# A change to a kernel

A Trainium2 kernel in Tile. Each change is traced through the code before it is run; then its result is given, and at the end why.

## The inputs

From the reference program:

~~~python
D_MODEL = 1024
BATCH = 1
SEQ = 1024
DEPTH = 1
GRID_W = 64
N_GROUPS = 4
GROUP_W = D_MODEL // N_GROUPS
MIX_W = N_GROUPS * GROUP_W
SSD_HEAD_DIM = 64
SSD_HEADS = GROUP_W // SSD_HEAD_DIM
SSD_BC_GROUPS = 2
SSD_STATE = 128
SSD_CONV = 3
SSD_CHUNK = 128
SSD_XBC = GROUP_W + 2 * SSD_BC_GROUPS * SSD_STATE
SSD_IN = GROUP_W + SSD_XBC + 2 * SSD_HEADS
NA_HEAD_DIM = 64
NA_HEADS = GROUP_W // NA_HEAD_DIM
NA_KH = 8
NA_KW = 16
NA_QB = 16
NA_KSPAN = 32
NA_IN = 3 * GROUP_W
ML_HEAD_DIM = 64
ML_HEADS = GROUP_W // ML_HEAD_DIM
ML_CHUNK = 128
ML_IN = 4 * GROUP_W + 4 * ML_HEADS
HY_CH = GROUP_W
HY_ORDER = 2
HY_CONV = 3
HY_EMB = 33
HY_FFN = 64
HY_SHORT_DECAY_FRAC = 0.3
HY_LONG_DECAY_FRAC = 1.5
HY_DECAY_TARGET = 1e-2
HY_IN = 3 * HY_CH
OFF_NA = SSD_IN
OFF_ML = OFF_NA + NA_IN
OFF_HY = OFF_ML + ML_IN
P_IN = OFF_HY + HY_IN
FFN_HIDDEN = int(math.ceil(8 * D_MODEL / 3 / 256)) * 256
NORM_EPS = 1e-6
kernel_name = "hybrid_parallel_mixer_encoder"
F32 = jnp.float32
~~~

## The kernel

This version passes the check below. Parts that the changes do not touch are left out, as marked.

~~~python
import math
from contextlib import ExitStack, nullcontext
import numpy as np
import concourse.bass as bass
import concourse.tile as tile
from concourse import mybir
F32 = mybir.dt.float32
F32R = mybir.dt.float32r
AF = mybir.ActivationFunctionType
ALU = mybir.AluOpType
AX = mybir.AxisListType
PSUM = bass.MemoryType.PSUM
DRAM = bass.MemoryType.DRAM
P = 128
L = 1024
D = 1024
NK = 8
NF = 22
EPS = 1e-6
NEG = -1e30
TWO_PI = 2.0 * math.pi
G_HY, G_SSD, G_NA, G_ML = 0, 6, 14, 20
N_WT = 28
N_GATE = 24
PC_C = 0
PC_MODB = 8
PC_HYW = 40
PC_SSW = 64
PC_MLP = 88
PC_GAIN = 92
PC_N = 100
PR_DTB, PR_ALOG, PR_D, PR_GB = 0, 8, 16, 20
PR_N = 36
_GDH = [d * 4 + g * 2 + h for g in range(2) for d in range(2) for h in range(2)]
def _w_in_columns():
    def blk(a, n):
        return [np.arange(a + i * P, a + (i + 1) * P) for i in range(n)]
    cols = []
    cols += blk(2840, 6)
    cols += blk(768, 2) + blk(512, 2) + blk(256, 2) + blk(0, 2)
    cols += blk(1032, 6)
    cols += blk(1800, 8)
    gate = [np.arange(2824, 2840), 1024 + np.array(_GDH)]
    return cols, np.concatenate(gate)
# ... lines 45 to 107 left out
NA_ROWS = [(0, 8), (0, 11), (4, 11), (8, 8)]
NA_KIND = [0, 1, 1, 2]
NA_NR = [8, 11, 8]
NA_CH = [[3, 3, 2], [3, 3, 3, 2], [3, 3, 2]]
NA_W = 440
# ... lines 113 to 183 left out
def _dump(K, dump):
    nc, ext, names = dump
    for n in names:
        t = getattr(K, n)
        ext[n] = nc.dram_tensor("dbg_" + n, t.shape, F32, kind="ExternalOutput").ap()
        nc.sync.dma_start(ext[n], t)
class Net:
    def __init__(self, nc, tc, d, out):
        self.nc, self.tc, self.d, self.out = nc, tc, d, out
        self.n = 0
    def first(self):
        return self.tc.high_priority(offset=2000)
    def split(self, hi, lo, src, hi_eng="act", lo_eng="dve"):
        nc = self.nc
        if hi_eng == "act":
            nc.scalar.copy(hi, src)
        elif hi_eng == "dve":
            nc.vector.tensor_copy(hi, src)
        else:
            nc.gpsimd.tensor_copy(hi, src)
        e = nc.vector if lo_eng == "dve" else nc.gpsimd
        e.tensor_tensor(lo, src, hi.bitcast(F32), op=ALU.subtract)
    def rsqrt(self, pool, ss, shape, n, tag, r=None):
        nc = self.nc
        v = pool.tile(shape, F32, tag=tag + "v", name=tag + "v")
        if r is None:
            r = pool.tile(shape, F32, tag=tag + "r", name=tag + "r")
        t = pool.tile(shape, F32, tag=tag + "t", name=tag + "t")
        nc.vector.tensor_scalar(v, ss, 1.0 / n, EPS, op0=ALU.mult, op1=ALU.add)
        nc.scalar.sqrt(t, v)
        nc.vector.reciprocal(r, t)
        nc.vector.tensor_tensor(t, r, r, op=ALU.mult)
        nc.vector.tensor_tensor(t, t, v, op=ALU.mult)
        nc.vector.tensor_scalar(t, t, -0.5, 1.5, op0=ALU.mult, op1=ALU.add)
        nc.vector.tensor_tensor(r, r, t, op=ALU.mult)
        return r
class Tags:
    def __init__(self, pool, **bufs):
        self.pool, self.bufs = pool, bufs
    def tile(self, shape, dt, tag, name=None, bufs=None):
        return self.pool.tile(shape, dt, tag=tag, name=name or tag, bufs=bufs or self.bufs.get(tag, 1))
class Slots:
    def __init__(self, *pools):
        self.at = [(p, i) for p, n in pools for i in range(n)]
        self.n = {}
    def tile(self, shape, dt, slots, name):
        if not isinstance(slots, int):
            n = self.n[slots] = self.n.get(slots, -1) + 1
            slots = slots[n % len(slots)]
        pool, i = self.at[slots]
        return pool.tile(shape, dt, tag=f"r{i}", name=name)
W_RAW, W_HI, W_LO = (8, 9, 10), (11, 12, 13), (14, 15, 16)
def build(nc, tc, d, out, dbg=None, dump=None):
    K = Net(nc, tc, d, out)
    with ExitStack() as es:
        def pool(name, stack=es, **kw):
            if "space" not in kw:
                kw["reuse_waits"] = "tile"
            return stack.enter_context(tc.tile_pool(name=name, bufs=1, **kw))
        def psum(name, stack, **bufs):
            return Tags(stack.enter_context(tc.tile_pool(name=name, bufs=1, space=PSUM, reuse_waits="tile")), **bufs)
        K.dp = pool("dr", space=DRAM)
        cp = K.cp = pool("cst")
        K.ident = cp.tile([P, P], F32, name="ident")
        nc.sync.dma_start(K.ident, d["c_ident"])
        K.pc = cp.tile([P, PC_N], F32, name="pc")
        nc.sync.dma_start(K.pc, d["pcols"])
        K.pr = cp.tile([P, PR_N], F32, name="pr")
        nc.sync.dma_start(K.pr, d["prows"].broadcast_to([P, PR_N]))
        K.mod1 = cp.tile([P, 16], F32, name="mod1")
        K.mod2 = cp.tile([P, 16], F32, name="mod2")
        K.m2c = cp.tile([P, 16], F32, name="m2c")
        K.cond = cp.tile([P, 8], F32, name="cond")
        K.ones = cp.tile([P, P], F32, name="ones")
        K.gn = cp.tile([P, 8, N_GATE], F32, name="gn")
        K.dta = cp.tile([P, 8, 16], F32, name="dta")
        K.a = cp.tile([P, 8, 8], F32, name="adt")
        K.std = cp.tile([P, 8], F32, name="std")
        cp.tile([P, 16], F32, name="pad")
# ... lines 263 to 265 left out
        K.kspec = [[dp.tile([P, 2, 256], F32, name=f"kspec{o}_{k}") for k in range(9)] for o in range(2)]
        K.gates = [[dp.tile([P, 8, P], F32, name=f"gate{o}_{j}") for j in range(2)] for o in range(2)]
        K.ct = dp.tile([2, P, L], F32, name="ct")
        K.bt = dp.tile([2, P, L], F32, name="bt")
        K.bn = dp.tile([P, 8, 256], F32, name="bn")
        K.xsn = dp.tile([P, 8, 256], F32, name="xsn")
        K.zn = dp.tile([P, 8, 256], F32, name="zn")
        K.qt = dp.tile([2, P, 8, P], F32, name="qt")
        K.kt = dp.tile([2, P, L], F32, name="kt")
        K.vn = dp.tile([2, 16, 40, 256], F32, name="vn")
        K.mqk = dp.tile([P, 8, 2, 2, P], F32, name="mqk")
        K.mvk = dp.tile([P, 8, 2, 256], F32, name="mvk")
        K.mon = dp.tile([P, 8, 256], F32, name="mon")
        K.yt = dp.tile([6, P, L], F32, name="yt")
        K.acr = dp.tile([64, P], F32, name="acr")
        K.macc = [dp.tile([P, 512], F32, name=f"macc{n}") for n in range(8)]
        K.gd = dp.tile([2, P, D], F32, name="gd")
        K.xd = [dp.tile([P, D], F32, name=f"xd{n}") for n in range(8)]
        K.ad = [dp.tile([P, L], F32, name=f"ad{n}") for n in range(NF)]
        K.afd = [dp.tile([P, 2, 512], F32, name=f"afd{n}") for n in range(4)]
        K.psd = [dp.tile([P, 2, 512], F32, name=f"psd{n}") for n in range(NF)]
        K.pg = psum("pg", es, g=4)
        right = ExitStack()
        def rpool(name, stack):
            return pool(name, stack, side="right")
# ... lines 291 to 323 left out
        K.x1 = [xr.tile([P, D], F32, name=f"x1_{t}", tag=f"r{t}") for t in range(8)]
        right.close()
        with ExitStack() as e2:
            K.pm = psum("pn", e2, m=4)
            lt = pool("lt", e2)
            rpool("edge", e2).tile([P, 120], F32, name="edge")
            rt = rpool("rt", e2)
            sp = Tags(pool("sm", e2))
            S = Slots((lt, 22), (xr, 8), (rt, 20))
# ... lines 333 to 340 left out
def start(K, hp, sp, between, mid):
    nc, d = K.nc, K.d
    V = nc.vector
    accs, mts = {}, {}
    slots = [f"{t}{k}" for k in range(NK) for t in ("hhi", "hlo")]
    for qs in ((0, 3), (1,), (2,)):
        if qs == (2,):
            between()
        for q in qs:
            accs[q] = sp.tile([P, 512], F32, f"acc{q}")
        for k in range(NK):
            for q in qs:
                acc, c = accs[q], K.cond[:, k:k + 1]
                if k % 2 == 0:
                    mts[q] = hp.tile([P, 2, 512], F32, name="mw", tag=slots.pop(0))
# ... lines 356 to 362 left out
                else:
                    t = acc if k == 0 else sp.tile([P, 512], F32, "pr", bufs=2)
# ... lines 365 to 367 left out
    ss = sp.tile([P, 8], F32, "ss")
    xs = []
    for g in range(4):
        xt = K.wp.tile([P, NK, 288], F32, ("whi", "wlo")[g % 2], name="x").rearrange("p a b -> p (a b)")
        for i in range(2):
# ... lines 373 to 375 left out
            jk = K.so.tile([P, D], F32, "st", name="jk")
            nc.scalar.activation(jk, x, AF.Square, accum_out=ss[:, n:n + 1])
            xs.append(x)
    def norm(h):
        r = K.rsqrt(sp, ss[:, 4 * h:4 * h + 4], [P, 4], D, f"ln{h}")
        for i in range(4):
            V.tensor_scalar_mul(xs[4 * h + i], xs[4 * h + i], r[:, i:i + 1])
    for q in (0, 3, 1, 2):
        ps = K.pm.tile([P, 512], F32, tag="m", name="psm")
        for n in range(4):
            nc.tensor.transpose(ps[:, n * P:(n + 1) * P], accs[q][:, n * P:(n + 1) * P], K.ident)
        mc = sp.tile([P, 2, 2], F32, "mc", bufs=2)
# ... lines 388 to 391 left out
    K.hhi = [hp.tile([P, L], F32R, name=f"hhi{k}", tag=f"hhi{k}") for k in range(NK)]
    K.hlo = [hp.tile([P, L], F32R, name=f"hlo{k}", tag=f"hlo{k}") for k in range(NK)]
    for h in range(2):
        norm(h)
        for k in range(NK):
            ps = K.pg.tile([P, 512], F32, tag="g", name="tps")
            for i in range(4):
                nc.tensor.transpose(ps[:, i * P:(i + 1) * P], xs[h * 4 + i][:, k * P:(k + 1) * P], K.ident)
            t = sp.tile([P, 512], F32, tag="tm") if k % 2 else K.so.tile([P, 512], F32, "st", name="tm")
# ... lines 401 to 405 left out
def w_group(K, n, gate=False, first=True):
    nc = K.nc
    whi, wlo = (K.wp.tile([P, NK, 288 if gate else 256], F32R, t, name=f"{t}{n}") for t in ("whi", "wlo"))
    for j in range(3 if gate else 2):
        w = P if j < 2 else N_GATE
        raw = K.wp.tile([P, NK, w], F32, "raw", name=f"raw{n}")
        nc.sync.dma_start(raw, K.d["w_in"][n + j] if j < 2 else K.d["w_gate"])
        c = slice(j * P, j * P + w)
        with K.first() if first else nullcontext():
            K.split(whi[:, :, c], wlo[:, :, c], raw, "act", "dve")
    return whi, wlo
def gemm_t(K, whi, wlo, j):
    nc = K.nc
    c = slice(j * P, (j + 1) * P)
    pss = []
    for h in range(2):
        t = slice(h * 512, (h + 1) * 512)
        ps = K.pg.tile([P, 512], F32, tag="g", name="gps")
        seq = [(w, x, k) for k in range(NK) for w, x in ((whi, K.hhi), (whi, K.hlo), (wlo, K.hhi))]
        for n, (w, x, k) in enumerate(seq):
            nc.tensor.matmul(ps, lhsT=w[:, k, c], rhs=x[k][:, t], start=n == 0, stop=n == len(seq) - 1)
        pss.append(ps)
    return pss
def gemm_n(K, whi, wlo, i, N=256):
    nc = K.nc
    t = slice(i * P, (i + 1) * P)
    ps = K.pg.tile([P, 512], F32, tag="g", name="gps")[:, :N]
    seq = [(w, x, k) for k in range(NK) for w, x in ((whi, K.hhi), (whi, K.hlo), (wlo, K.hhi))]
    for n, (w, x, k) in enumerate(seq):
        nc.tensor.matmul(ps, lhsT=x[k][:, t], rhs=w[:, k, :N], start=n == 0, stop=n == len(seq) - 1)
    return ps
def conv3(K, pss, acc, pcol):
    nc, pc = K.nc, K.pc
    w0, w1, w2, b = (pc[:, pcol + i:pcol + i + 1] for i in range(4))
    m, a = ALU.mult, ALU.add
    with K.first():
        for h in range(2):
            nc.scalar.activation(acc[:, h * 512:(h + 1) * 512], pss[h], AF.Identity, bias=b, scale=w1)
        for o, s, w in ((acc[:, 1:513], pss[0], w0), (acc[:, 513:1024], pss[1][:, :511], w0),
                        (acc[:, 0:511], pss[0][:, 1:512], w2), (acc[:, 511:1023], pss[1], w2)):
            nc.vector.scalar_tensor_tensor(o, in0=s, scalar=w, in1=o, op0=m, op1=a)
def to_natural(K, acc, dst, j):
    nc = K.nc
    for h in range(2):
        ps = K.pg.tile([P, 512], F32, tag="g", name="nps")
        for i in range(4):
            nc.tensor.transpose(ps[:, i * P:(i + 1) * P], acc[:, (h * 4 + i) * P:(h * 4 + i + 1) * P], K.ident)
        nc.scalar.copy(dst[:, h * 4:h * 4 + 4, j * P:(j + 1) * P], ps.rearrange("p (i c) -> p i c", i=4))
C4, C8, S8 = math.cos(math.pi / 4), math.cos(math.pi / 8), math.sin(math.pi / 8)
def dft16_fwd(K, sp, Z, emit):
    nc = K.nc
    V, G = nc.vector, nc.gpsimd
    A, S, M = ALU.add, ALU.subtract, ALU.mult
    W = Z.shape[2]
    def T(n, tag):
        return sp.tile([P, n, W], F32, tag=tag, name=tag)
    def stt(o, x, s, y, op):
        V.scalar_tensor_tensor(o, in0=x, scalar=s, in1=y, op0=M, op1=op)
# ... lines 464 to 499 left out
    V.tensor_tensor(sm, ab, gd, op=A)
    V.tensor_tensor(df, ab, gd, op=S)
    b1 = T(2, "n2")
    stt(b1, pq, C4, Z[:, 0:5:4], A)
    y1 = T(2, "yk")
    V.tensor_tensor(y1, b1, sm, op=A)
# ... lines 506 to 509 left out
    emit(7, y7)
    b3 = T(2, "n2")
    stt(b3[:, 0], pq[:, 0], -C4, Z[:, 0], A)
    stt(b3[:, 1], pq[:, 1], C4, Z[:, 4], S)
# ... lines 514 to 520 left out
ORDER = (0, 8, 4, 2, 6, 1, 7, 3, 5)
def dft16_inv(K, sp, g, X):
    nc = K.nc
    V, G = nc.vector, nc.gpsimd
    A, S, M = ALU.add, ALU.subtract, ALU.mult
    W = X.shape[2]
    def T(n, tag):
        return sp.tile([P, n, W], F32, tag=tag, name=tag)
    def stt(o, x, s, y, op):
        V.scalar_tensor_tensor(o, in0=x, scalar=s, in1=y, op0=M, op1=op)
    g08 = T(2, "n2")
    V.tensor_tensor(g08[:, 0], g[0][:, 0], g[8][:, 0], op=A)
    V.tensor_tensor(g08[:, 1], g[0][:, 0], g[8][:, 0], op=S)
    a = T(4, "n4")
    V.tensor_tensor(a[:, 0:2], g08, g[4], op=A)
    V.tensor_tensor(a[:, 2:4], g08, g[4], op=S)
    p26, m26 = T(2, "n2"), T(2, "n2")
    V.tensor_tensor(p26, g[2], g[6], op=A)
    V.tensor_tensor(m26, g[2], g[6], op=S)
    vw = T(2, "n2")
    V.tensor_tensor(vw[:, 0], m26[:, 0], p26[:, 1], op=A)
    V.tensor_tensor(vw[:, 1], p26[:, 1], m26[:, 0], op=S)
    E = X
# ... lines 544 to 548 left out
    stt(E[:, 5:8:2], vw, -C4, a[:, 1:4:2], A)
    s17, d17, s35, d35 = (T(2, "n2") for _ in range(4))
    V.tensor_tensor(s17, g[1], g[7], op=A)
    V.tensor_tensor(d17, g[1], g[7], op=S)
    V.tensor_tensor(s35, g[3], g[5], op=A)
    V.tensor_tensor(d35, g[3], g[5], op=S)
    t = T(2, "n2")
    V.tensor_tensor(t[:, 0], s17[:, 0], s35[:, 0], op=A)
    V.tensor_tensor(t[:, 1], d17[:, 1], d35[:, 1], op=S)
    V.tensor_tensor(X[:, 0:5:4], E[:, 0:5:4], t, op=A)
    q = T(2, "n2")
    V.tensor_tensor(q[:, 0], s17[:, 0], s35[:, 0], op=S)
    V.tensor_tensor(q[:, 1], d17[:, 1], d35[:, 1], op=A)
    qq = T(2, "n2")
    V.tensor_tensor(qq[:, 0], q[:, 0], q[:, 1], op=A)
    V.tensor_tensor(qq[:, 1], q[:, 1], q[:, 0], op=S)
    stt(X[:, 2:7:4], qq, C4, E[:, 2:7:4], A)
    ag, bd = T(2, "n2"), T(2, "n2")
    V.tensor_tensor(ag[:, 0], d17[:, 0], s35[:, 1], op=A)
    V.tensor_tensor(ag[:, 1], d17[:, 0], s35[:, 1], op=S)
# ... lines 569 to 574 left out
def sin_layer(K, sp, ps, pcol, o):
    nc, V = K.nc, K.nc.vector
# ... lines 577 to 580 left out
    u = sp.tile([P, 512], F32, "n2", name="su")
    n = sp.tile([P, 512], F32, "n2", name="sn")
# ... lines 583 to 586 left out
        V.scalar_tensor_tensor(u, in0=n, scalar=-c, in1=u, op0=ALU.mult, op1=ALU.add)
    V.tensor_scalar(u, u, 3.1415925, -3.1415925, op0=ALU.min, op1=ALU.max)
    nc.scalar.activation(o, u, AF.Sin)
def hyena_mlp(K, sp):
    nc, d = K.nc, K.d
    ft = sp.tile([33, L], F32, "n4", name="ft")
    nc.sync.dma_start(ft, d["c_feats"])
    w1 = sp.tile([33, 64], F32, "w1")
    nc.sync.dma_start(w1, d["w1"])
    w2 = sp.tile([P, 64], F32, "w2")
    for c in range(2):
        nc.sync.dma_start(w2[64 * c:64 * c + 64], d["w2"])
    ps = K.pm.tile([P, 512], F32, "m", name="fps")
    for c in range(2):
        nc.tensor.matmul(ps[64 * c:64 * c + 64], lhsT=w1, rhs=ft[:, c * 512:(c + 1) * 512], start=True, stop=True)
    h1 = sp.tile([P, 512], F32, "n2", name="h1")
    sin_layer(K, sp, ps, PC_MLP, h1)
    h2 = K.h2 = sp.tile([P, 512], F32, "h2")
    pq = [K.pm.tile([P, 512], F32, "m", name="fps") for _ in range(2)]
    t = sp.tile([P, 512], F32, "n2", name="t2")
    for c in range(2):
        r = slice(64 * c, 64 * c + 64)
        nc.tensor.matmul(pq[c][r], lhsT=w2[r], rhs=h1[r], start=True, stop=True)
        nc.scalar.copy(t[r], pq[c][r])
    sin_layer(K, sp, t, PC_MLP + 2, h2)
def hyena_filters(K, sp):
    nc, d = K.nc, K.d
    V, G = nc.vector, nc.gpsimd
    h2 = K.h2
    for o in range(2):
        w3 = sp.tile([P, 512], F32, "w3")
        for c in range(2):
            nc.sync.dma_start(w3[64 * c:64 * c + 64], d["w3"][:, o * 512:(o + 1) * 512])
        hp = sp.tile([P, 8, 256], F32, "hp")
        hm = sp.tile([P, 8, 256], F32, "hm")
        pn = K.pm.tile([P, 512], F32, "m", name="nps")[:, :256]
        pss = {}
        for j in (0, 4, 1, 5, 2, 6, 3, 7):
            if j < 4:
                for b in (j, j + 4):
                    r = slice(64 * (b // 4), 64 * (b // 4) + 64)
                    pss[b] = K.pm.tile([P, 512], F32, "m", name="fps")
                    nc.tensor.matmul(pss[b], lhsT=h2[r, j * P:(j + 1) * P], rhs=w3[r], start=True, stop=True)
            ps = pss[j]
            dc = sp.tile([P, 1, 256], F32, "n1", name="dc")
            nc.sync.dma_start(dc[:, 0], d["c_decay"][:, j])
            hf = sp.tile([P, 2, 256], F32, "n2", name="hf")
            V.tensor_tensor(hf, ps.rearrange("p (a b) -> p a b", a=2), dc.broadcast_to([P, 2, 256]), op=ALU.mult)
            hff = hf.rearrange("p a b -> p (a b)")
            s1 = sp.tile([P, 512], F32, "n2", name="s1")
            nc.scalar.activation(s1, hff, AF.Square)
            V.tensor_tensor(s1[:, 0:256], s1[:, 0:256], s1[:, 256:512], op=ALU.add)
            nc.tensor.matmul(pn, lhsT=K.ones, rhs=s1[:, 0:256], start=j == 0, stop=j == 7)
            if j == 0:
                G.memset(hf[0:1, 1, :], 0.0)
            V.tensor_tensor(hp[:, j], hf[:, 0], hf[:, 1], op=ALU.add)
            V.tensor_tensor(hm[:, j], hf[:, 0], hf[:, 1], op=ALU.subtract)
        if o == 0:
            yield
        fsc = K.rsqrt(sp, pn, [P, 256], 1.0, "fn")
        skip = sp.tile([P, 256], F32, "skip")
        nc.sync.dma_start(skip, d["skip"][:, 256 * o:256 * o + 256].broadcast_to([P, 256]))
        for q, (src, la, lb) in enumerate(((hp, 0, 1), (hm, 1, 0))):
            def emit(k, y):
                cx = k not in (0, 8)
                tab = sp.tile([P, 2, P], F32, "tab")
                nc.sync.dma_start(tab, d["c_tf"][k][:, 0:3:2] if q == 0 else d["c_tf"][k][:, 0:2])
                ps = K.pm.tile([P, 512], F32, "m", name="kps")[:, :256]
                nc.tensor.matmul(ps, lhsT=tab[:, la], rhs=y[:, 0], start=True, stop=not cx)
                if cx:
                    nc.tensor.matmul(ps, lhsT=tab[:, lb], rhs=y[:, 1], start=False, stop=True)
                ks = sp.tile([P, 256], F32, "ks")
                V.tensor_tensor(ks, ps, fsc, op=ALU.mult)
                if q == 0:
                    V.tensor_tensor(ks, ks, skip, op=ALU.add)
                nc.scalar.dma_start(K.kspec[o][k][:, q], ks)
            dft16_fwd(K, sp, src, emit)
def hyena_conv(K, sp, Z, o):
    nc, d = K.nc, K.d
    V, G = nc.vector, nc.gpsimd
    g = {}
    def emit(k, y):
        cx = k not in (0, 8)
        tab = sp.tile([P, 3, P], F32, tag="tab", name="tab")
        nc.sync.dma_start(tab, d["c_tf"][k])
        tai = sp.tile([P, 3, P], F32, tag="tai", name="tai")
        nc.sync.dma_start(tai, d["c_ti"][k])
        ks = sp.tile([P, 2, 256], F32, tag="ks", name="ks")
        nc.sync.dma_start(ks, K.kspec[o][k])
        ps = K.pm.tile([P, 2, 256], F32, tag="m", name="fps")
        nc.tensor.matmul(ps[:, 0], lhsT=tab[:, 0], rhs=y[:, 0], start=True, stop=not cx)
        if cx:
            nc.tensor.matmul(ps[:, 0], lhsT=tab[:, 2], rhs=y[:, 1], start=False, stop=True)
        nc.tensor.matmul(ps[:, 1], lhsT=tab[:, 1], rhs=y[:, 0], start=True, stop=not cx)
        if cx:
            nc.tensor.matmul(ps[:, 1], lhsT=tab[:, 0], rhs=y[:, 1], start=False, stop=True)
        ta = sp.tile([P, 2, 256], F32, tag="n2", name="ta")
        tb = sp.tile([P, 2, 256], F32, tag="n2", name="tb")
        V.tensor_tensor(ta, ps, ks[:, 0:1].broadcast_to([P, 2, 256]), op=ALU.mult)
        V.tensor_tensor(tb, ps, ks[:, 1:2].broadcast_to([P, 2, 256]), op=ALU.mult)
        rt = sp.tile([P, 2, 256], F32, tag="rt", name="rt")
        V.tensor_tensor(rt[:, 0], ta[:, 0], tb[:, 1], op=ALU.subtract)
        V.tensor_tensor(rt[:, 1], ta[:, 1], tb[:, 0], op=ALU.add)
        ps = K.pm.tile([P, 2, 256], F32, tag="m", name="ips")
        nc.tensor.matmul(ps[:, 0], lhsT=tai[:, 0], rhs=rt[:, 0], start=True, stop=False)
        nc.tensor.matmul(ps[:, 0], lhsT=tai[:, 1], rhs=rt[:, 1], start=False, stop=True)
        gk = sp.tile([P, 2, 256], F32, tag="yk", name="gk")
        if cx:
            nc.tensor.matmul(ps[:, 1], lhsT=tai[:, 0], rhs=rt[:, 1], start=True, stop=False)
            nc.tensor.matmul(ps[:, 1], lhsT=tai[:, 2], rhs=rt[:, 0], start=False, stop=True)
            nc.scalar.copy(gk, ps)
        else:
            nc.scalar.copy(gk[:, 0], ps[:, 0])
        g[k] = gk
    dft16_fwd(K, sp, Z, emit)
    dft16_inv(K, sp, g, Z)
def hyena(K, sp, w0):
    nc = K.nc
    V = nc.vector
    z = sp.tile([P, 8, 256], F32, "z")
    late = Late()
    for n in (1, 2, 0):
        whi, wlo = w0 if n == 1 else w_group(K, G_HY + 2 * n)
        for j in range(2):
            pss = gemm_t(K, whi, wlo, j)
            acc = K.so.tile([P, L], F32, "st", name="acc")
            conv3(K, pss, acc, PC_HYW + 4 * (2 * n + j))
            late.run()
            if n == 0:
# ... lines 716 to 720 left out
    for o in range(2):
        hyena_conv(K, sp, z, o)
        for j in range(2):
            gate = sp.tile([P, 8, P], F32, "gate")
            nc.sync.dma_start(gate, K.gates[o][j])
            V.tensor_tensor(zj[j], zj[j], gate, op=ALU.mult)
    finish_mixer(K, sp, zj, 2, "n2")
class Late:
    def __init__(self):
        self.fn = None
    def add(self, fn, *a):
        self.fn = lambda: fn(*a)
    def run(self):
        if self.fn:
            self.fn()
        self.fn = None
def finish_mixer(K, sp, y, m, tag):
    nc = K.nc
    ss = sp.tile([P, 2, 8], F32, "fss")
    for i in range(8):
        for j in range(2):
            jk = sp.tile([P, P], F32, "jk", bufs=2)
            nc.scalar.activation(jk, y[j][:, i], AF.Square, accum_out=ss[:, j, i:i + 1])
    nc.vector.tensor_tensor(ss[:, 0], ss[:, 0], ss[:, 1], op=ALU.add)
    r = K.rsqrt(sp, ss[:, 0], [P, 8], 256, "fm")
    for j in range(2):
        nc.vector.tensor_tensor(y[j], y[j], r[:, :, None].broadcast_to([P, 8, P]), op=ALU.mult)
        for h in range(2):
            st = sp.tile([P, 512], F32, tag, name="yst")
            ps = K.pm.tile([P, 512], F32, "m", name="yps")
            for i in range(4):
                nc.tensor.transpose(ps[:, i * P:(i + 1) * P], y[j][:, h * 4 + i], K.ident)
            nc.scalar.copy(st, ps)
            nc.scalar.dma_start(K.yt[2 * m + j][:, h * 512:(h + 1) * 512], st)
def _st(K, name, shape=(P, L)):
    return K.so.tile(list(shape), F32, "st", name=name)
def _natural(K, acc, dst, j):
    nt = _st(K, "nt", (P, 8, P))
    to_natural(K, acc, nt, 0)
    K.nc.scalar.dma_start(dst[:, :, j * P:(j + 1) * P], nt)
def _to(K, dst):
    return lambda h, t: K.nc.scalar.dma_start(dst[:, h * 4:h * 4 + 4], t)
def _nat_cols(K, n, fn, dst, gate=False):
    whi, wlo = w_group(K, n, gate)
    for h in range(2):
        t = _st(K, "no", (P, 4, 256))
        for i in range(4):
            ps = gemm_n(K, whi, wlo, h * 4 + i, 256 + N_GATE if gate else 256)
            with K.first():
                fn(t[:, i], ps[:, :256])
            if gate:
                K.nc.scalar.copy(K.gn[:, h * 4 + i], ps[:, 256:])
        dst(h, t)
def _t_cols(K, n, fn):
    whi, wlo = w_group(K, n)
    for j in range(2):
        fn(j, gemm_t(K, whi, wlo, j))
def _plain(K, dst, scale=None):
    nc = K.nc
    def fn(j, pss):
        t = _st(K, "pl")
        for h in range(2):
            o = t[:, h * 512:(h + 1) * 512]
            with K.first():
                nc.scalar.mul(o, pss[h], 1.0 if scale is None else scale)
        o = dst[j]
        nc.scalar.dma_start(o, t if len(o.shape) == 2 else t.rearrange("p (c t) -> p c t", c=8))
        return t
    return fn
# ... lines 790 to 807 left out
def project_na(K):
    nc = K.nc
    def na_q(j, pss):
        t = _st(K, "nq")
        tv = t.rearrange("p (a f r c) -> p a f r c", a=4, f=2, r=4)
        for h in range(2):
            pv = pss[h].rearrange("p (a r f c) -> p a r f c", a=2, r=4, f=2)
            for a in range(2):
                for f in range(2):
                    nc.scalar.mul(tv[:, h * 2 + a, f], pv[:, a, :, f], 0.125)
        nc.scalar.dma_start(K.qt[j], t.rearrange("p (a b) -> p a b", a=8))
# ... lines 819 to 821 left out
    def store(h, t):
        for f in range(2):
            for q in range(2):
                c = q * 64 + f * 24
                nc.scalar.dma_start(vn[f, h, q], t[c:c + 40])
    _nat_cols(K, G_NA + 4, lambda o, i: nc.scalar.copy(o, i), store)
def project_ml(K):
    nc = K.nc
    mq, mk = (_plain(K, [K.mqk[:, :, n, j] for j in range(2)], f) for n, f in ((0, None), (1, 0.125)))
    _t_cols(K, G_ML, mq)
    _t_cols(K, G_ML + 2, lambda j, pss: _natural(K, mk(j, pss), K.mvk[:, :, 1], j))
    _nat_cols(K, G_ML + 4, lambda o, i: nc.scalar.copy(o, i), _to(K, K.mvk[:, :, 0]))
    _nat_cols(K, G_ML + 6, lambda o, i: nc.scalar.activation(o, i, AF.Tanh, scale=0.5), _to(K, K.mon))
def gates(K, sp):
    nc = K.nc
    V, G = nc.vector, nc.gpsimd
    X = K.dta
# ... lines 839 to 842 left out
    e = sp.tile([P, 128], F32, tag="ge")
    s = sp.tile([P, 128], F32, tag="gs")
    s2 = sp.tile([P, 128], F32, tag="gs2")
    q = sp.tile([P, 128], F32, tag="gpoly")
    V.scalar_tensor_tensor(e, in0=Xf, scalar=-1.0, in1=Xf, op0=ALU.mult, op1=ALU.max)
# ... lines 848 to 850 left out
    V.tensor_tensor(s, s, e, op=ALU.mult)
    V.tensor_tensor(s2, s, s, op=ALU.mult)
    V.tensor_scalar_mul(q, s2, 1.0 / 17)
    for c in (15, 13, 11, 9, 7, 5, 3):
        V.scalar_tensor_tensor(q, in0=q, scalar=1.0 / c, in1=s2, op0=ALU.add, op1=ALU.mult)
    V.scalar_tensor_tensor(q, in0=q, scalar=1.0, in1=s, op0=ALU.add, op1=ALU.mult)
    V.tensor_scalar_max(e, Xf, 0.0)
    V.scalar_tensor_tensor(Xf, in0=q, scalar=2.0, in1=e, op0=ALU.mult, op1=ALU.add)
    K.dt = X[:, :, 0:8]
    na = sp.tile([P, 8], F32, tag="na")
# ... lines 861 to 863 left out
def ssd(K, sp):
    nc, d = K.nc, K.d
    V, G = nc.vector, nc.gpsimd
    tri = sp.tile([P, 4, P], F32, "tri")
# ... lines 868 to 870 left out
    def load(src, name):
        t = sp.tile([P, 256], F32, "cb", name=name)
        nc.sync.dma_start(t if len(src.shape) == 2 else t.rearrange("p (g t) -> p g t", g=2), src)
        return t
    ac = sp.tile([P, 2, 8, 2, 2], F32, "sac")
# ... lines 876 to 878 left out
    for n, mats in enumerate(((0, 1), (2, 3), None)):
        ps = K.pm.tile([P, 512], F32, "m", name="eps")[:, :64].rearrange("p (d x) -> p d x", d=2)
# ... lines 881 to 883 left out
        if n == 1:
            acn = sp.tile([P, 8, 2, 4], F32, "sacn")
            for dr in range(2):
                V.tensor_copy(acn[:, :, dr], ps[:, dr].rearrange("p (c q) -> p c q", c=8))
        t = sp.tile([P, 8, 2, 2, 2], F32, f"sex{n}")
# ... lines 889 to 892 left out
    ps = K.pm.tile([P, 512], F32, "m", name="aps")[:64, :P]
    nc.tensor.transpose(ps, acn.rearrange("p c d q -> p (c d q)"), K.ident)
    art = sp.tile([64, P], F32, "sart")
    nc.scalar.copy(art, ps)
    nc.scalar.dma_start(K.acr, art)
    selc = sp.tile([16, 8, P], F32R, "selc")
    nc.gpsimd.dma_start(selc, d["c_selc"])
    low = sp.tile([16, 1], F32, "slow")
    nc.sync.dma_start(low, d["c_low"])
    ar = sp.tile([16, L], F32R, "sar")
    acr = K.acr.rearrange("(c q) t -> c (q t)", c=8)
    for i in range(2):
        arow = sp.tile([16, 512], F32, "sE")
        for j in range(2):
            nc.sync.dma_start(arow[j * 8:(j + 1) * 8], acr[:, i * 512:(i + 1) * 512])
        hi = sp.tile([16, 512], F32R, "sW")
        V.tensor_copy(hi, arow)
        V.scalar_tensor_tensor(ar[:, i * 512:(i + 1) * 512], in0=hi.bitcast(F32), scalar=low, in1=arow, op0=ALU.mult, op1=ALU.add)
    nac = sp.tile([P, 8, 2, 4], F32, "snac")
    V.tensor_scalar_mul(nac, acn, -1.0)
    wdt = sp.tile([P, 8, 2, 2, 2], F32, "swdt")
    V.tensor_tensor(wdt.rearrange("p c g d h -> p c (g d h)"), K.dt, dte.rearrange("p c g d h -> p c (g d h)"), op=ALU.mult)
    pv = sp.tile([P, 8, 2, 2, 2, 64], F32, "spv")
    G.memset(pv[:, 0, :, 0], 0.0)
    G.memset(pv[:, 7, :, 1], 0.0)
    for c in range(8):
        bn, xs = load(K.bn[:, c], "bnc"), load(K.xsn[:, c], "xsc")
        xd = sp.tile([P, 2, 2, 2, 64], F32, "sxd", bufs=2)
# ... lines 921 to 924 left out
        ps = K.pm.tile([P, 512], F32, "m", name="cps").rearrange("p (g x) -> p g x", g=2)
# ... lines 926 to 933 left out
    for i in range(7):
        for dr in range(2):
            c, n = (i, i + 1) if dr == 0 else (7 - i, 6 - i)
            tm = sp.tile([P, 2, 2, 64], F32, "stm")
# ... lines 938 to 943 left out
    for c in range(8):
        cs = slice(c * P, (c + 1) * P)
        C = load(K.ct[:, :, cs].rearrange("g p t -> p g t"), "cc").rearrange("p (g t) -> p g t", g=2)
        B = load(K.bt[:, :, cs].rearrange("g p t -> p g t"), "bc").rearrange("p (g t) -> p g t", g=2)
        xs, zn = load(K.xsn[:, c], "xsc"), load(K.zn[:, c], "znc")
        dm = sp.tile([P, 2, 2, P], F32, "sdm", bufs=2)
# ... lines 950 to 957 left out
        ps = [K.pm.tile([P, 512], F32, "m", name="sps") for _ in range(2)]
        for dr in range(2):
            nc.tensor.matmul(ps[dr], lhsT=selc[:, c], rhs=ar[:, dr * 512:(dr + 1) * 512], start=True, stop=True)
        E = sp.tile([P, 512], F32, "sE")
# ... lines 962 to 966 left out
        V.tensor_tensor(E, E, dm.rearrange(f), op=ALU.mult)
        gd = K.pm.tile([P, 512], F32, "m", name="gps")
# ... lines 969 to 971 left out
        W = sp.tile([P, 4, P], F32, "sW")
# ... lines 973 to 977 left out
        op = K.pm.tile([P, 512], F32, "m", name="ops")
# ... lines 979 to 981 left out
        t1 = sp.tile([P, 8, 64], F32, "st1")
# ... lines 983 to 988 left out
        V.tensor_tensor(yc, yc, dp, op=ALU.add)
# ... lines 990 to 992 left out
        V.tensor_tensor(yc, yc, zn, op=ALU.mult)
    finish_mixer(K, sp, [y[:, :, j * P:(j + 1) * P] for j in range(2)], 0, "sE")
def mlstm_rows(K, sp0, sp):
    nc, d = K.nc, K.d
    V, G = nc.vector, nc.gpsimd
    K.oneh = sp0.tile([P, 2, 512], F32R, "oneh")
    K.sel1 = sp0.tile([P, 2, P], F32R, "sel1")
    K.mlm = sp0.tile([P, 2, 512], F32R, "mlm")
    K.idr = sp0.tile([P, P], F32R, "idr")
# ... lines 1002 to 1005 left out
    selr = sp.tile([P, 2, P], F32, "selr")
    nc.sync.dma_start(selr, d["c_selr"])
    smask = sp.tile([36, L], F32, "smask")
    nc.sync.dma_start(smask, d["c_smask"])
    noneh = K.noneh = sp0.tile([64, 4], F32, "noneh")
    G.memset(noneh, 0.0)
    nc.sync.dma_start(noneh[:36], d["c_noneh"])
    ng = sp.tile([P, 8, P], F32, "ng")
# ... lines 1014 to 1020 left out
    li = sp.tile([64, L], F32, "mli")
    lf = sp.tile([64, L], F32, "mlf")
    for h in range(2):
        ps = K.pm.tile([P, 512], F32, "m", name="rps")
# ... lines 1025 to 1028 left out
    b = sp.tile([64, L], F32, tag="mb")
    M = K.M = sp0.tile([64, L], F32, "mM")
    d0 = sp.tile([36, L], F32, tag="md0")
# ... lines 1032 to 1035 left out
    g = sp.tile([64, L], F32, tag="ng", name="mg")
    V.tensor_tensor(g, li, b, op=ALU.subtract)
# ... lines 1038 to 1041 left out
    mp = sp.tile([64, 8], F32, tag="mmp")
    me = sp.tile([64, 8], F32, tag="mme")
# ... lines 1044 to 1049 left out
    x1 = sp.tile([P, L], F32, tag="md0", name="mx1")
    x2 = sp.tile([64, L], F32, tag="mli", name="mx2")
# ... lines 1052 to 1054 left out
    V.tensor_tensor(x2.rearrange(cv, c=8), g.rearrange(cv, c=8), me[:, :, None].broadcast_to([64, 8, P]), op=ALU.subtract)
    en = K.en = sp0.tile([P, 8, 3, 2, 4], F32, "men")
    for c2 in range(4):
        ps = K.pm.tile([P, 512], F32, tag="m", name="xps").rearrange("p (c x) -> p c x", c=2)
# ... lines 1059 to 1065 left out
    wip = K.wip = sp0.tile([P, 8, 2, 2, 2], F32, "mwip")
    emp = K.emp = sp0.tile([P, 8, 2, 2, 2], F32, "memp")
# ... lines 1068 to 1070 left out
    wi2 = sp.tile([P, 2, 8, 4], F32, tag="mwi2")
    for dr in range(2):
        G.tensor_copy(wi2[:, dr], en[:, :, 0, dr])
    ps = K.pm.tile([P, 512], F32, tag="m", name="dcp")[:, :64].rearrange("p (d x) -> p d x", d=2)
    for dr in range(2):
        nc.tensor.matmul(ps[:, dr], lhsT=selr[:, dr], rhs=wi2[:, dr].rearrange("p c h -> p (c h)"), start=True, stop=True)
    dec = K.dec = sp0.tile([P, 2, 8, 2], F32, "mdec")
# ... lines 1078 to 1081 left out
    gr = K.gr = sp0.tile([P, L], F32R, "mgr")
    nc.scalar.copy(gr[0:64], g)
    V.tensor_tensor(gr[64:128], g, gr[0:64].bitcast(F32), op=ALU.subtract)
def mlstm(K, sp):
    nc, d = K.nc, K.d
    V, G = nc.vector, nc.gpsimd
    en, wip, emp, dec, gr, M, noneh = K.en, K.wip, K.emp, K.dec, K.gr, K.M, K.noneh
    oneh, sel1, mlm, idr = K.oneh, K.sel1, K.mlm, K.idr
    kvs = [sp.tile([P, 2, 4, 65], F32, f"mkv{n}") for n in range(3)]
    for kv in kvs:
        G.memset(kv[:, 0, :, 64:65], 1.0)
    pv = sp.tile([P, 2, 8, 2, 65], F32, "mpv")
    G.memset(pv[:, 0, 0], 0.0)
    G.memset(pv[:, 1, 7], 0.0)
    for c in range(8):
# ... lines 1097 to 1099 left out
        kw = sp.tile([P, 2, 4, 64], F32, "mkw", bufs=2)
        for dr in range(2):
            G.tensor_tensor(kw[:, dr], kn, en[:, c, 2, dr][:, :, None].broadcast_to([P, 4, 64]), op=ALU.mult)
        ps = K.pm.tile([P, 512], F32, "m", name="mcs")[:, :260].rearrange("p (d j e) -> p d j e", d=2, j=2)
# ... lines 1104 to 1117 left out
    y = sp.tile([P, 8, 256], F32, "my")
    for c in range(8):
        cs = slice(c * P, (c + 1) * P)
        qk = sp.tile([P, 2, 2, P], F32, "mqk", bufs=2)
# ... lines 1122 to 1125 left out
        mt = sp.tile([64, 4, P], F32, tag="mmt", bufs=1)
        V.tensor_tensor(mt, M[:, cs][:, None, :].broadcast_to([64, 4, P]), noneh[:, :, None].broadcast_to([64, 4, P]), op=ALU.mult)
        mbd = sp.tile([P, 4, P], F32R, tag="mbd", bufs=2)
        nc.scalar.copy(mbd[0:64], mt)
        V.tensor_tensor(mbd[64:128], mt, mbd[0:64].bitcast(F32), op=ALU.subtract)
        S = []
        for q in range(2):
            ps = K.pm.tile([P, 512], F32, tag="m", name="mS")[:, :256].rearrange("p (j t) -> p j t", j=2)
# ... lines 1134 to 1138 left out
        for dr in range(2):
            ps = K.pm.tile([P, 512], F32, tag="m", name="mD")
# ... lines 1141 to 1143 left out
            sd = sp.tile([P, 4, P], F32, tag="msd", bufs=3)
# ... lines 1145 to 1148 left out
        tt = sp.tile([P, 2, 4, 65], F32, tag="mtt", bufs=2)
        for q in range(2):
            pi = K.pm.tile([P, 512], F32, tag="m", name="mpi")[:, :260].rearrange("p (x e) -> p x e", e=65)
# ... lines 1152 to 1155 left out
            pa = K.pm.tile([P, 512], F32, tag="m", name="mpa")[:, :260].rearrange("p (x e) -> p x e", e=65)
# ... lines 1157 to 1162 left out
        nd = sp.tile([P, 8], F32, tag="mnd", bufs=2)
        V.scalar_tensor_tensor(nd, in0=tv[:, :, 64], scalar=-1.0, in1=tv[:, :, 64], op0=ALU.mult, op1=ALU.max)
        V.tensor_tensor(nd, nd, emp[:, c].rearrange("p q j d -> p (q j d)"), op=ALU.max)
        V.reciprocal(nd, nd)
        hh = sp.tile([P, 2, 2, 2, 64], F32, tag="mhh", bufs=2)
# ... lines 1168 to 1171 left out
    ss = sp.tile([P, 32], F32, "mss")
    for c in range(8):
        sq = sp.tile([P, 256], F32, "msq")
# ... lines 1175 to 1178 left out
    for c in range(8):
        if c % 2 == 0:
            og2 = sp.tile([P, 2, 256], F32, "mkw", name="mog", bufs=2)
# ... lines 1182 to 1186 left out
    for j in range(2):
        for h in range(2):
            st = sp.tile([P, 512], F32, "msd", bufs=3, name="yst")
            ps = K.pm.tile([P, 512], F32, "m", name="yps")
# ... lines 1191 to 1194 left out
def attention(K, sp, S):
    nc, d = K.nc, K.d
    V, G = nc.vector, nc.gpsimd
    qts, kts = [], []
    for j in range(2):
        qt = S.tile([P, 8, P], F32, 30 + j, "nq")
        kt = S.tile([P, L], F32, 32 + j, "nk")
# ... lines 1202 to 1205 left out
    def unit(ti, f, j, vw):
# ... lines 1207 to 1213 left out
        bias = S.tile([P, 2, NA_W], F32, (38, 39), "nb")
        nc.sync.dma_start(bias[:, :, :nk], d["nab"][kind, f, :, 2 * j:2 * j + 2, :nk])
        pss = []
        for q in range(2):
            r = slice(64 * q, 64 * q + 64)
            pb = K.pm.tile([P, 512], F32, "m", name="nS")
            pss.append(pb)
            nc.tensor.matmul(pb[:, :nk], lhsT=qt[r, i], rhs=ktv[r, r0:r0 + nr, f * 24:f * 24 + 40], start=True, stop=True)
        sm = sp.tile([P, 2], F32, "nsm", bufs=2)
        for q in range(2):
            pb = pss[q]
            sp2 = S.tile([P, 512 + NA_W], F32, (44, 45, 46, 47), "nsb")
            sb = sp2[:, 512:]
            mx = sp.tile([P, 1], F32, "nmx", bufs=3)
# ... lines 1228 to 1231 left out
            pt = K.pm.tile([P, 512], F32, "m", name="nT").rearrange("p (n x) -> p n x", n=4)
# ... lines 1233 to 1246 left out
    for a in range(2):
        yp = [S.tile([P, 2, 512], F32R, 42 + j, "ny") for j in range(2)]
        ys = [(y[:, 0], y[:, 1]) for y in yp]
        for ti in (2 * a, 2 * a + 1):
            for f in range(2):
                vw = S.tile([120, 4, 256], F32, (40, 41), "nvw")
# ... lines 1253 to 1258 left out
                if ti == 0 and f == 0:
                    K.g1 = S.tile([P, D], F32, 18, "g1")
                    nc.sync.dma_start(K.g1, K.gd[0])
            ss = sp.tile([P, 2, 2], F32, "fss", bufs=2)
            for j in range(2):
                for f in range(2):
                    jk = sp.tile([P, P], F32, "jk")
# ... lines 1266 to 1269 left out
            for j in range(2):
                ps = K.pm.tile([P, 512], F32, "m", name="yps")[:, :256]
# ... lines 1272 to 1279 left out
        if a == 0:
            yield
            w = load_wo(K, S, 2, lambda n: [S.tile([P, D], F32R, 34 + 2 * n + b, "now") for b in range(2)])
        ss = sp.tile([P, 4], F32, "xss")
        for t in range(4):
            x1 = K.x1[4 * a + t]
            for h in range(2):
                ps = K.pm.tile([P, 512], F32, "m", name="ops")
                out_part(K, ps, ys, w, slice(t * P, (t + 1) * P), h)
                V.tensor_tensor(x1[:, h * 512:(h + 1) * 512], x1[:, h * 512:(h + 1) * 512], ps, op=ALU.add)
            jk = S.tile([P, D], F32, 48, "xjk")
# ... lines 1291 to 1297 left out
def modulation2(K, sp):
    nc, d = K.nc, K.d
    V = nc.vector
    mv = K.mod2
    for n in range(8):
        acc = sp.tile([P, 512], F32, "mxacc", bufs=2)
        for k in range(NK):
            mt = sp.tile([P, 512], F32, "mxw")
# ... lines 1306 to 1313 left out
def modulation2_sums(K, sp):
    nc, d = K.nc, K.d
    V = nc.vector
    mv = K.mod2
    for n in (0, 1, 6, 7, 2, 3, 4, 5):
        acc = sp.tile([P, 512], F32, "mxacc", bufs=2)
        nc.sync.dma_start(acc, K.macc[n])
        if 2 <= n < 6:
            ps = K.pm.tile([P, 512], F32, tag="m", name="m2p")
# ... lines 1323 to 1330 left out
        else:
            m, h = n // 6, n % 2
            hs = slice(h * 512, (h + 1) * 512)
            bb = sp.tile([P, 512], F32, "mxw", name="mxb")
            nc.sync.dma_start(bb, d["modbg"][m:m + 1, hs].broadcast_to([P, 512]))
            ps = K.pm.tile([P, 512], F32, tag="m", name="mgp")
# ... lines 1337 to 1339 left out
def load_wo(K, S, ct, tiles):
    nc, d = K.nc, K.d
    w = []
    for n, c in enumerate((ct, ct + 1)):
        hi, lo = tiles(n)
        raw = S.tile([P, D], F32, W_RAW, "wor")
        nc.sync.dma_start(raw, d["w_out"][c * P:(c + 1) * P])
        nc.vector.scalar_tensor_tensor(raw, in0=raw, scalar=K.pc[:, PC_GAIN + c:PC_GAIN + c + 1], in1=K.g1,
                                       op0=ALU.mult, op1=ALU.mult)
        K.split(hi, lo, raw, "act", "dve")
        w.append((hi, lo))
    return w
def out_part(K, ps, ys, w, ts, h):
    hs = slice(h * 512, (h + 1) * 512)
    seq = [(ys[c][a][:, ts], w[c][b][:, hs]) for c in range(2) for a, b in ((0, 0), (1, 0), (0, 1))]
    for n, (l, r) in enumerate(seq):
        K.nc.tensor.matmul(ps, lhsT=l, rhs=r, start=n == 0, stop=n == 5)
def out_round(K, S, n, ct, first):
    nc = K.nc
    w = load_wo(K, S, ct, lambda i: [S.tile([P, D], F32R, t, "wo" + n) for t, n in ((W_HI, "wh"), (W_LO, "wl"))])
    ys = []
    for j in range(2):
        o = (n % 2) * 4 + 2 * j
        hi = S.tile([P, L], F32R, o, "yh")
        lo = S.tile([P, L], F32R, o + 1, "yl")
        raw = S.tile([P, L], F32, W_RAW, "yr")
# ... lines 1366 to 1368 left out
    for t in range(8):
        if first:
            nc.sync.dma_start(K.x1[t], K.d["x"][t * P:(t + 1) * P, :])
        for h in range(2):
            ps = K.pg.tile([P, 512], F32, "g", name="gps")
# ... lines 1374 to 1376 left out
def ffn(K, sp, S, at):
    nc, d = K.nc, K.d
    V = nc.vector
    H = 512
    def transposed(pool, tag, a, k):
        ps = pool.tile([P, H], F32, tag=tag, name="tps")
        for i in range(4):
            nc.tensor.transpose(ps[:, i * P:(i + 1) * P], K.x1[4 * a + i][:, k * P:(k + 1) * P], K.ident)
        return ps
    def modulated(o, ps, k):
        nc.scalar.activation(o, ps, AF.Identity, bias=K.mod2[:, k:k + 1], scale=K.mod2[:, 8 + k:9 + k])
    def product(ps, w, x, start):
        n = 0
        for a, b in ((0, 0), (0, 1), (1, 0)):
            for k in range(4):
                nc.tensor.matmul(ps, lhsT=w[a][:, k], rhs=x[k][b], start=start and n == 0, stop=n == 11, skip_group_check=not start)
                n += 1
    def pair(t, slots, name):
        hi, lo = (S.tile([P, NK, P], F32R, s, name + n) for s, n in zip(slots, "hl"))
        K.split(hi, lo, t)
        return [(hi[:, c], lo[:, c]) for c in (slice(0, 4), slice(4, 8))]
    def load(src, f, slot):
        t = S.tile([P, NK, P], F32, slot, src)
        nc.sync.dma_start(t, d[src][f])
        return t
    A = {}
    with K.first():
        for q in range(4):
            t = S.tile([P, 2, H], F32, (17, 21), "af")
            for i in range(2):
                k = 2 * q + i
                modulated(t[:, i], transposed(K.pg, "g", 0, k), k)
                hp = S.tile([P, 2, H], F32R, k, "hp")
# ... lines 1410 to 1414 left out
    for j in range(4):
        af = S.tile([P, 2, H], F32, (22, 19), "afr")
# ... lines 1417 to 1419 left out
        t = [S.tile([P, 2, H], F32, s, "as") for s in ((23, 20), 24, 25)]
# ... lines 1421 to 1423 left out
        V.tensor_tensor(S1, a21, a22, op=ALU.add)
# ... lines 1425 to 1427 left out
        for n, x in (("S2", S2), ("S1", S1), ("S3", S3), ("S4", S4), ("22", a22)):
            hl = S.tile([P, 2, H], F32R, slots[n][j], "A" + n)
            K.split(hl[:, 0], hl[:, 1], x)
            A.setdefault(n, []).append((hl[:, 0], hl[:, 1]))
    for f in range(NF):
        with K.first():
            b11, b21 = pair(load("wg", f, W_RAW), (W_HI, W_LO), "wg")
        z = K.pg.tile([P, H], F32, "g", name="Z")
        ps1 = S.tile([P, 2, H], F32, (17, 18, 21), "ps")
# ... lines 1437 to 1441 left out
    def weights(f):
        wg, wu = load("wg", f, (22, 8)), load("wu", f, (24, 9))
        t12 = S.tile([P, NK, P], F32, (26, 10), "t12")
        t4 = S.tile([P, 4, P], F32, (19, 16), "t4")
# ... lines 1446 to 1450 left out
        V.tensor_tensor(B12, B22, B12, op=ALU.subtract)
        w["T3"], w["22"] = pair(wu, ((20, 12), (23, 15)), "T3")
        V.tensor_tensor(t4, B21, t12[:, 4:8], op=ALU.subtract)
        hl = S.tile([P, 2, 4, P], F32R, (25, 13), "t4s")
# ... lines 1455 to 1458 left out
        ws = [weights(0)]
    for f in range(NF):
        ps1 = S.tile([P, 2, H], F32, (27, 0, 1, 2), "psr")
# ... lines 1462 to 1466 left out
        X, Y = (K.pm.tile([P, H], F32, "m", name=n) for n in "XY")
        p1, s1 = ps1[:, 0], ps1[:, 1]
        uv = S.tile([P, 2, H], F32, (3, 4), "uv")
        u, v = uv[:, 0], uv[:, 1]
        product(X, w["T2"], A["S2"], True)
        V.tensor_tensor(u, X, p1, op=ALU.add)
        product(Y, w["T1"], A["S1"], True)
        V.tensor_tensor(v, Y, p1, op=ALU.add)
        product(X, w["T3"], A["S3"], False)
        V.tensor_tensor(v, X, v, op=ALU.add)
        product(Y, w["22"], A["S4"], False)
        V.tensor_tensor(u, Y, u, op=ALU.add)
        a = S.tile([P, L], F32, (5, 6, 7), "a")
        V.tensor_tensor(a[:, 0:H], u, s1, op=ALU.mult)
        product(X, w["T4"], A["22"], False)
        V.tensor_tensor(p1, X, p1, op=ALU.add)
# ... lines 1483 to 1485 left out
    g2 = S.tile([P, D], F32, 0, "g2")
    nc.sync.dma_start(g2, K.gd[1])
    fg = S.tile([P, D], F32, 1, "fg")
    nc.sync.dma_start(fg, d["fing"].broadcast_to([P, D]))
    ss = sp.tile([P, 2, 8], F32, "ss")
    for dh in range(2):
        ds = slice(dh * H, (dh + 1) * H)
        acc = [K.pm.tile([P, H], F32, "m", name="dps") if i < 4 else K.pg.tile([P, H], F32, "g", name="dps") for i in range(8)]
        def part(f2):
            raw = S.tile([P, 2, H], F32, (17, 9, 10, 11), "wdr")
            nc.sync.dma_start(raw, d["wd"].rearrange("(a b p) e -> a p b e", b=2, p=P)[f2, :, :, ds])
            wh = S.tile([P, 2, H], F32R, (18, 12, 13, 14), "wdh")
            wl = S.tile([P, 2, H], F32R, (21, 15, 16, 8), "wdl")
            K.split(wh, wl, raw)
            out = []
            for b in range(2):
                f = 2 * f2 + b
                a = S.tile([P, L], F32, (19, 20, 46, 47, 48, 49), "ar")
                nc.sync.dma_start(a, K.ad[f])
                early = dh == 0 and f < 2
                ah = S.tile([P, L], F32R, 22 + 2 * f if early else (31, 33, 35, 37, 39, 41, 43, 45), "ah")
                al = S.tile([P, L], F32R, 23 + 2 * f if early else (30, 32, 34, 36, 38, 40, 42, 44), "al")
# ... lines 1508 to 1510 left out
        def products(p, i):
            f, ah, al, wh, wl = p
            ts = slice(i * P, (i + 1) * P)
            for n, (x, m) in enumerate(((ah, wh), (al, wh), (ah, wl))):
                nc.tensor.matmul(acc[i], lhsT=x[:, ts], rhs=m, start=f == 0 and n == 0, stop=f == NF - 1 and n == 2)
# ... lines 1516 to 1519 left out
        ps = [p for f2 in range(NF // 2 - 3, NF // 2) for p in part(f2)]
        if dh == 0:
            K.x1 = [S.tile([P, D], F32, 22 + n, f"xn{n}") for n in range(8)]
            for n in range(8):
                nc.sync.dma_start(K.x1[n], K.xd[n])
        for n in range(8):
            for p in ps:
                products(p, n)
            t = S.tile([P, H], F32, (2, 3), "dt")
# ... lines 1529 to 1531 left out
            jk = S.tile([P, H], F32, (4, 5), "jk")
# ... lines 1533 to 1542 left out
def kernel(**inputs):
    import concourse.bacc as bacc
    from concourse.bass_utils import run_bass_kernel_spmd
    nc = bacc.Bacc("TRN2", target_bir_lowering=False, num_devices=1)
    arrays = _prep(inputs)
    d = {n: nc.dram_tensor(n, v.shape, F32, kind="ExternalInput").ap() for n, v in arrays.items()}
    out = nc.dram_tensor("out", (L, D), F32, kind="ExternalOutput").ap()
    with tile.TileContext(nc) as tc:
        build(nc, tc, d, out)
    r = run_bass_kernel_spmd(nc, [arrays], core_ids=[0])
    return r.results[0]["out"].reshape(1, L, D)
~~~

## The check

Each version is built for the chip and then run in the instruction-level simulator with its race detector on. The run must end, and the outputs must be finite and agree with the reference within bounds. A version can fail by a data race, a semaphore race, a deadlock, NaN or inf, wrong values, a read of memory that it has not written, or a refusal by the build. The simulator fills memory that was never written with NaN and refuses most reads of bytes that still belong to an earlier tile. Tile gives a tile its slot at its first write; tiles of one tag take their slots in the order in which the code first writes them, while other ready work may be reordered; a deadlock over slots is found when the kernel is built.

## Change 1, to the kernel above

~~~diff
--- before.py
+++ after.py
@@ -614,11 +614,14 @@
     V, G = nc.vector, nc.gpsimd
     h2 = K.h2
     for o in range(2):
-        w3 = sp.tile([P, 512], F32, "w3")
+        w3 = sp.tile([P, 512], F32, "n2", name="w3")
         for c in range(2):
             nc.sync.dma_start(w3[64 * c:64 * c + 64], d["w3"][:, o * 512:(o + 1) * 512])
-        hp = sp.tile([P, 8, 256], F32, "hp")
-        hm = sp.tile([P, 8, 256], F32, "hm")
+        ws = sp.tile([P, 2, 256], F32, "ws")
+        V.tensor_tensor(ws[:, 0], w3[:, 0:256], w3[:, 256:512], op=ALU.add)
+        V.tensor_tensor(ws[:, 1], w3[:, 0:256], w3[:, 256:512], op=ALU.subtract)
+        h = sp.tile([P, 2, 8, 256], F32, "h")
+        hp, hm = h[:, 0], h[:, 1]
         pn = K.pm.tile([P, 512], F32, "m", name="nps")[:, :256]
         pss = {}
         for j in (0, 4, 1, 5, 2, 6, 3, 7):
@@ -626,26 +629,29 @@
                 for b in (j, j + 4):
                     r = slice(64 * (b // 4), 64 * (b // 4) + 64)
                     pss[b] = K.pm.tile([P, 512], F32, "m", name="fps")
-                    nc.tensor.matmul(pss[b], lhsT=h2[r, j * P:(j + 1) * P], rhs=w3[r], start=True, stop=True)
+                    nc.tensor.matmul(pss[b], lhsT=h2[r, j * P:(j + 1) * P], rhs=ws[r].rearrange("p a b -> p (a b)"),
+                                     start=True, stop=True)
             ps = pss[j]
             dc = sp.tile([P, 1, 256], F32, "n1", name="dc")
             nc.sync.dma_start(dc[:, 0], d["c_decay"][:, j])
-            hf = sp.tile([P, 2, 256], F32, "n2", name="hf")
-            V.tensor_tensor(hf, ps.rearrange("p (a b) -> p a b", a=2), dc.broadcast_to([P, 2, 256]), op=ALU.mult)
-            hff = hf.rearrange("p a b -> p (a b)")
-            s1 = sp.tile([P, 512], F32, "n2", name="s1")
-            nc.scalar.activation(s1, hff, AF.Square)
-            V.tensor_tensor(s1[:, 0:256], s1[:, 0:256], s1[:, 256:512], op=ALU.add)
-            nc.tensor.matmul(pn, lhsT=K.ones, rhs=s1[:, 0:256], start=j == 0, stop=j == 7)
+            V.tensor_tensor(h[:, :, j], ps.rearrange("p (a b) -> p a b", a=2), dc.broadcast_to([P, 2, 256]), op=ALU.mult)
+            s1 = sp.tile([P, 2, 256], F32, "n2", name="s1")
+            nc.scalar.activation(s1, h[:, :, j], AF.Square)
+            for q in range(2):
+                nc.tensor.matmul(pn, lhsT=K.ones, rhs=s1[:, q], start=j == 0 and q == 0, stop=j == 7 and q == 1)
             if j == 0:
-                G.memset(hf[0:1, 1, :], 0.0)
-            V.tensor_tensor(hp[:, j], hf[:, 0], hf[:, 1], op=ALU.add)
-            V.tensor_tensor(hm[:, j], hf[:, 0], hf[:, 1], op=ALU.subtract)
+                t0 = sp.tile([1, 1, 256], F32, "n1", name="t0")
+                V.tensor_tensor(t0[:, 0], h[0:1, 0, 0], h[0:1, 1, 0], op=ALU.add)
+                V.tensor_scalar_mul(h[0:1, :, 0], t0.broadcast_to([1, 2, 256]), 0.5)
         if o == 0:
             yield
-        fsc = K.rsqrt(sp, pn, [P, 256], 1.0, "fn")
-        skip = sp.tile([P, 256], F32, "skip")
-        nc.sync.dma_start(skip, d["skip"][:, 256 * o:256 * o + 256].broadcast_to([P, 256]))
+        skip = sp.tile([1, 256], F32, "skip")
+        nc.sync.dma_start(skip, d["skip"][:, 256 * o:256 * o + 256])
+        fsc = K.rsqrt(sp, pn, [P, 256], 2.0, "fn")
+        for q in range(2):
+            V.tensor_tensor(h[:, q], h[:, q], fsc[:, None, :].broadcast_to([P, 8, 256]), op=ALU.mult)
+            if q == 0:
+                V.tensor_tensor(hp[0:1, 0], hp[0:1, 0], skip, op=ALU.add)
         for q, (src, la, lb) in enumerate(((hp, 0, 1), (hm, 1, 0))):
             def emit(k, y):
                 cx = k not in (0, 8)
@@ -656,9 +662,7 @@
                 if cx:
                     nc.tensor.matmul(ps, lhsT=tab[:, lb], rhs=y[:, 1], start=False, stop=True)
                 ks = sp.tile([P, 256], F32, "ks")
-                V.tensor_tensor(ks, ps, fsc, op=ALU.mult)
-                if q == 0:
-                    V.tensor_tensor(ks, ks, skip, op=ALU.add)
+                nc.scalar.copy(ks, ps)
                 nc.scalar.dma_start(K.kspec[o][k][:, q], ks)
             dft16_fwd(K, sp, src, emit)
 def hyena_conv(K, sp, Z, o):
~~~

### Trace

1. The diff in order.
 - `w3` moves from its own tag to tag `n2` (2 KiB per partition).
 - New `ws` [P,2,256] (2 KiB) holds the sum and difference of the two halves of `w3`.
 - `hp` and `hm` (8 KiB each) become views of one tile `h` [P,2,8,256] (16 KiB).
 - The filter matmul's rhs is `ws[r]` flattened.
 - `hf` goes. The decay multiply writes `h[:, :, j]`, `s1` is [P,2,256] in `n2`, and `pn` takes two matmuls per trip.
 - The memset of row 0 becomes `t0` (tag `n1`) plus a scaled broadcast.
 - `skip` is [1,256], `rsqrt` gets 2.0, and `fsc` and `skip` are applied to `h` before the transform.
 - `ks` becomes a ScalarE copy from PSUM.

2. Values of the filter. Call the old halves a (columns 0:256) and b (256:512) of `h2.T @ w3`. The new rhs has columns 0:256 = w3a + w3b and 256:512 = w3a - w3b, so by linearity PSUM holds [a+b | a-b]. The multiply by `dc` gives `h[:,0,j]` = (a+b)·dc, the old `hp[:, j]`, and `h[:,1,j]` = (a-b)·dc, the old `hm[:, j]`. Rows agree: block 0 uses r = 0:64, block 4 uses r = 64:128, and `ws` fills both because both `w3` DMAs precede the two 128-partition VectorE operations. `ws[r].rearrange(...)` is [64,512], 512 fp32 columns, exactly one bank.

3. Norm. Does the sum change? Old: a² + b² summed. New: (a+b)² + (a-b)² = 2(a² + b²). `rsqrt` computes `ss * (1.0/n) + EPS`; with n = 2.0 that is a² + b² + EPS, the old value. The ones matmul sums over all 128 partitions and gives every output partition the same number.

4. Accumulation flags of `pn`. First trip j = 0: q = 0 has start true, q = 1 start false. Middle trip j = 5: both false. The order ends at 7: q = 1 has stop true. That is 16 matmuls. Could another start clear the bits of `pn`? The Trainium skill's PSUM page says a first matmul clears its own 2 KiB bank on the quadrants written. `pn` is a slice of a [P,512] fp32 tile, hence a whole bank, and the `pss` tiles are other live tiles. No clear reaches it.

5. Time zero. Old: b's row 0 of block 0 is zeroed after the square is taken, so hp = hm = a·dc there. New: the `activation(s1, h[:, :, j], AF.Square)` precedes the rewrite in the code, and Tile keeps that read before the write, so the norm still includes b at lag zero as before. Then `t0` = (a+b)dc + (a-b)dc = 2a·dc, and 0.5 times it goes to both `h[0:1,0,0]` and `h[0:1,1,0]`. Shapes: `t0[:, 0]` is [1,256], the broadcast is [1,2,256], and the output `h[0:1, :, 0]` is [1,2,256]. All start at partition 0, so no quadrant difference arises. The values match up to rounding.

6. Tag `n1`. With `dc` already written and read by the multiply at j = 0, `t0` needs a slot. Even if the tag has one buffer, `dc` has its last reader behind it, so `t0` gets the slot. The next `dc`, for j = 4, waits for the 0.5 multiply, which depends on nothing later. No cycle.

7. Tag `n2`. `w3` is written by two DMAs and read only by the two operations that make `ws`, both before any later `n2` tile in the code. Earlier `n2` tiles from `hyena_mlp` end in `sin_layer`, whose last reader produces `h2`. Does `w3` wait on something behind it? No: its readers need only `ws`, whose old users are the matmuls of the previous `o`. In the loop each `s1` is read by its two matmuls and freed. Nothing in `n2` is held over the `yield`. The buffer count is in left-out lines, but this path holds fewer than the old one, which had `hf` and `s1` together.

8. One tile `h` in place of two. For o = 1 the first write of `h` waits for both transforms of o = 0. Those are earlier in the code, and their emits need `m` banks requested earlier than the o = 1 `pss` banks. The write waits on past work only. The part past the `yield` reads `h` and `pn`, held as `hp`, `hm` and `pn` were before.

9. Scaling moved before the DFT. The transform acts along p and j; `fsc` varies only with channel and is the same on all partitions. It commutes with the linear transform. `fsc[:, None, :].broadcast_to([P, 8, 256])` matches `h[:, q]`. The in-place write names the same elements as the read. The Trainium skill's VectorE page gives `tensor_tensor` no 2-port mode, so the half-split overlap hazard does not apply; the overlap is exact in any case.

10. Skip as an impulse. Old: real part of every frequency plus skip. New: skip added to `hp[0:1, 0]`, block 0 row 0. The position is lag zero, since the old code removed b's value exactly there. `b1 = C4*pq + Z[:, 0:5:4]` gives Z[:,0] coefficient 1. Is row 0 of the real table 1? `_constants` is left out. The old code, however, adds unscaled skip to a spectrum made with the same tables that transform z; a table scale other than 1 would leave skip and filter scaled differently, so a correct passing version implies unit scale. For q = 1, `hm` receives no skip, as before. The q = 0 addition follows the `fsc` multiply of `hp`, so skip is not scaled.

11. Is `skip` read within what was written? The DMA fills [1,256] and the add reads [1,256]. The old broadcast from `d["skip"][:, ...]` to [P,256] fits a leading size of 1.

12. `nc.scalar.copy(ks, ps)`: PSUM read by ScalarE, fp32 into SBUF, legal. The DMA out of `ks` on the same queue gets its wait from Tile, as issue order alone would not do. `hp` is now a view with shape [P,8,256], so `Z.shape[2]` is 256. Left-out lines of `dft16_fwd` act within that view.

13. Space: -2 (`w3`) + 2 (`ws`), -16 + 16 (`hp`, `hm` to `h`), and `skip` is 1 KiB per partition either way. Growth is zero on the printed tags.

14. Weighing. No step ended in a fault. The riskiest new access is the skip impulse at `hp[0:1, 0]`, closed by the lag-zero position of the removed `G.memset(hf[0:1, 1, :], 0.0)` together with the old unscaled `ks + skip`. What remains open is the unseen tables and tag uses elsewhere. The forecast is that the version will pass.

Verdict before the run: it passes the check (chance of passing: 89 in 100).

### Result

The version passed the check. It also gave the right result on a Trainium2 chip.

## Why change 1 passed

A near version was refused by the build:

~~~text
ValueError: Not enough space for pool "st" with 16.28125 kb per partition, max_allocated=0 in MemoryType.SB. There was 14.96875 kb per partition left
  Pool allocated at kernel.py:242
  line 1555, in kernel: build(nc, tc, d, out)
  line 238, in build: with ExitStack() as es:
~~~

From that version to this one:

~~~diff
--- before.py
+++ after.py
@@ -615,5 +615,5 @@
     h2 = K.h2
     for o in range(2):
-        w3 = sp.tile([P, 512], F32, "w3")
+        w3 = sp.tile([P, 512], F32, "n2", name="w3")
         for c in range(2):
             nc.sync.dma_start(w3[64 * c:64 * c + 64], d["w3"][:, o * 512:(o + 1) * 512])
@@ -641,5 +641,5 @@
                 nc.tensor.matmul(pn, lhsT=K.ones, rhs=s1[:, q], start=j == 0 and q == 0, stop=j == 7 and q == 1)
             if j == 0:
-                t0 = sp.tile([1, 1, 256], F32, "t0")
+                t0 = sp.tile([1, 1, 256], F32, "n1", name="t0")
                 V.tensor_tensor(t0[:, 0], h[0:1, 0, 0], h[0:1, 1, 0], op=ALU.add)
                 V.tensor_scalar_mul(h[0:1, :, 0], t0.broadcast_to([1, 2, 256]), 0.5)
~~~

The change most easily breaks on space. `ws` needs 2 KiB per partition, while `w3` must still exist to form it, and the lag-zero fix needs `t0`, another 1 KiB even though it uses one partition.

In the near version both `w3` and `t0` have tags of their own, so the filters' tags grow by 3 KiB over the passing kernel. The build refused pool "st": 16.28125 KiB asked, 14.96875 left, short by 1.3125.

`w3 = sp.tile([P, 512], F32, "n2", name="w3")` gives back 2 KiB, and `"n1", name="t0"` gives back 1. Both tags already hold tiles of that size, so neither grows. By this sum the first line alone would cover the shortfall and the second alone would not; neither was run. The rule, that tiles of one tag share slots sized to the largest while pools must fit the partition, comes from the language and the message.

Sharing is safe because `w3` is last read in making `ws`, and `t0` follows the last read of its `dc`.

The values hold too: (a+b)² + (a-b)² is twice the old sum, divided by 2.0. Half of `h[0:1, 0, 0]` plus `h[0:1, 1, 0]` restores lag zero, where the skip is then added as an impulse.

The trace in hindsight. The forecast was right. Step 13 decided the space question: -2 + 2, -16 + 16 and an unchanged 1 KiB recount to zero growth, with `t0` and `w3` placed in existing tags by steps 6 and 7. Steps 2, 3, 5 and 9 decided the values. Step 10 inferred the table scale from the old code, with `_constants` left out, and the weight of `Z[:, 0]` from the partly left-out `dft16_fwd`; the correct values in the simulator and on the chip settle both. Step 7 rested on an unseen buffer count for `n2`; the completed build settles that no slot deadlock arises.

To carry over. When a rewrite adds a combined copy of a weight or a small scratch tile, add each new tag at its full per-partition size, and check that a tile moved to a shared tag has its last read before later tiles need the slot.
